# A change to a kernel

A Trainium2 kernel in Tile. Each change is traced through the code before it is run; then its result is given, and at the end why.

## The inputs

From the reference program:

~~~python
D_MODEL = 1024
BATCH = 1
SEQ = 256
DEPTH = 2
DIFF_QK_DIM = 64
DIFF_V_DIM = 2 * DIFF_QK_DIM
N_DIFF_HEADS = (D_MODEL // 2) // DIFF_V_DIM
DIFF_WIDTH = N_DIFF_HEADS * DIFF_V_DIM
SG_GROUP_DIM = 128
N_SG_GROUPS = (D_MODEL // 2) // SG_GROUP_DIM
SG_WIDTH = N_SG_GROUPS * SG_GROUP_DIM
MIX_WIDTH = DIFF_WIDTH + SG_WIDTH
CHUNK = 128
QK_COLS = N_DIFF_HEADS * 2 * DIFF_QK_DIM
IN_COLS = 2 * QK_COLS + DIFF_WIDTH + 2 * SG_WIDTH
ROPE_THETA = 10000.0
Q_BLOCK = 128
N_EXPERT_GROUPS = 4
EXPERTS_PER_GROUP = 8
N_EXPERTS = N_EXPERT_GROUPS * EXPERTS_PER_GROUP
TOP_K_IN_GROUP = 2
D_EXPERT = 512
DEEPNORM_ALPHA = (2.0 * DEPTH) ** 0.25
DEEPNORM_BETA = (8.0 * DEPTH) ** -0.25
LN_EPS = 1e-5
ADA_SCALE = 0.1
kernel_name = "hymba_diffattn_sgmlp_hmoe_deepnorm"
~~~

The reference program's inputs, by name, type and shape:

~~~text
x: float32 [1, 256, 1024]
c: float32 [1, 1024]
w_ada: float32 [2, 1024, 6144]
b_ada: float32 [2, 6144]
w_in: float32 [2, 1024, 2560]
lambda_q1: float32 [2, 64]
lambda_k1: float32 [2, 64]
lambda_q2: float32 [2, 64]
lambda_k2: float32 [2, 64]
subln_g: float32 [2, 128]
sg_ln_g: float32 [2, 4, 128]
sg_ln_b: float32 [2, 4, 128]
w_spatial: float32 [2, 4, 128, 128]
b_spatial: float32 [2, 4, 128]
w_out: float32 [2, 1024, 1024]
ln1_g: float32 [2, 1024]
ln1_b: float32 [2, 1024]
w_group: float32 [2, 1024, 4]
b_group: float32 [2, 4]
w_router: float32 [2, 4, 1024, 8]
b_router: float32 [2, 4, 8]
w_gate: float32 [2, 32, 1024, 512]
w_up: float32 [2, 32, 1024, 512]
w_down: float32 [2, 32, 512, 1024]
ln2_g: float32 [2, 1024]
ln2_b: float32 [2, 1024]
~~~

## The kernel

This version passes the check below. Parts that the changes do not touch are left out, as marked.

~~~python
import math
from contextlib import ExitStack
import concourse.bass as bass
import concourse.tile as tile
from concourse import mybir
from concourse._compat import with_exitstack
F32 = mybir.dt.float32
BF16 = mybir.dt.bfloat16
I32 = mybir.dt.int32
AF = mybir.ActivationFunctionType
ALU = mybir.AluOpType
AX = mybir.AxisListType
PSUM = bass.MemoryType.PSUM
P = 128
SLOTS = 64
RING = 16
UNCOND = 4
EPS = 1e-5
LNEXP = "natural_log_exp_and_others"
OFF = 1024.0
@with_exitstack
def kernel_body(
# ... lines 23 to 28 left out
):
    nc = tc.nc
    V, S, G, T = nc.vector, nc.scalar, nc.gpsimd, nc.tensor
    L = w_in.shape[0]
    D = x.shape[2]
    NT = x.shape[1]
    NTC = NT // P
    KD = D // P
    DE = w_gate.shape[3]
    KF = DE // P
    NE = w_gate.shape[1]
    NG = w_group.shape[2]
    EG = NE // NG
    NQ = NE // 4
    H = 4
    ALPHA = (2.0 * L) ** 0.25
    HALF = D // 2
    ctx.enter_context(tc.manual_schedule())
    ring = ctx.enter_context(tc.tile_pool(name="ring", bufs=1))
    const = ctx.enter_context(tc.tile_pool(name="const", bufs=1))
    small = ctx.enter_context(tc.tile_pool(name="small", bufs=2))
    rows = ctx.enter_context(tc.tile_pool(name="rows", bufs=2))
    pa = ctx.enter_context(tc.tile_pool(name="pa", bufs=2, space=PSUM))
    py = ctx.enter_context(tc.tile_pool(name="py", bufs=4, space=PSUM))
    pm = ctx.enter_context(tc.tile_pool(name="pm", bufs=2, space=PSUM))
    stream = []
    def add(key, src):
        stream.append((key, src))
    def add_k(keys_srcs):
        for hf in range(2):
            for key, w in keys_srcs:
                add(key + (hf,), w.rearrange("(p k) f -> p k f", k=KD)[:, 4 * hf:4 * hf + 4, :])
    def add_ada(l, qs):
        add_k([(("ada", l, q), w_ada[l][:, q * 512:(q + 1) * 512]) for q in qs])
    def add_in(l, secs):
        for s in secs:
            add_k([(("in", l, s), w_in[l][:, s * 512:(s + 1) * 512])])
    def add_out(l):
        for hf in (1, 0):
            for h in range(2):
                add(("out", l, h, hf), w_out[l][hf * 512:(hf + 1) * 512, h * 512:(h + 1) * 512]
                    .rearrange("(k p) f -> p k f", p=P))
    def add_experts(l):
        for e in range(0, NE, 2):
            for nm, w in (("gate", w_gate), ("up", w_up)):
                add_k([((nm, l, e + j), w[l, e + j]) for j in (0, 1)])
            for h in range(2):
                for j in (0, 1):
                    add(("down", l, e + j, h), w_down[l, e + j][:, h * 512:(h + 1) * 512]
                        .rearrange("(k p) f -> p k f", p=P))
    Q_, K_, V_, U_, VS_ = 0, 1, 2, 3, 4
# ... lines 80 to 95 left out
    slots = [ring.tile([P, 4 * 512], F32, tag=f"w{i}", name=f"w{i}") for i in range(RING)]
    held = {}
# ... lines 98 to 113 left out
    def done(*keys):
        done_keys.update(keys)
        while pos["done"] < len(stream) and stream[pos["done"]][0] in done_keys:
            held.pop(stream[pos["done"]][0])
            pos["done"] += 1
        pump()
    cT = const.tile([P, KD], F32, name="cT")
    nc.sync.dma_start(cT, c.rearrange("o (p k) -> (o p) k", k=KD))
    X = const.tile([P, NTC, KD, P], F32, name="X")
    hT = const.tile([P, KD, NT], F32, name="hT")
    def Xn(tci, half=None):
        v = X[:, tci] if half is None else X[:, tci, :, half * 64:(half + 1) * 64]
        return v.rearrange("t k p -> t p k")
    badac = const.tile([P, L, 6, KD], F32, name="badac")
    nc.sync.dma_start(badac, b_ada.rearrange("l (s p k) -> p l s k", s=6, k=KD))
    cos = const.tile([P, NTC, 32], F32, name="cos")
    nc.sync.dma_start(cos, rope_cos.rearrange("(c p) f -> p c f", p=P))
    sin = const.tile([P, NTC, 32], F32, name="sin")
    nc.sync.dma_start(sin, rope_sin.rearrange("(c p) f -> p c f", p=P))
    pump(6)
    for tci in range(NTC):
        nc.sync.dma_start(hT.rearrange("p k t -> p (k t)")[:, tci * D:(tci + 1) * D], x[0, tci * P:(tci + 1) * P, :])
    pump()
    ident = const.tile([P, P], F32, name="ident")
    G.memset(ident, 0.0)
    G.affine_select(ident, ident, pattern=[[-1, P]], base=0, channel_multiplier=1,
                    compare_op=ALU.not_equal, fill=1.0)
    identb = const.tile([P, P], BF16, name="identb")
    V.tensor_copy(identb, ident)
    maskb = const.tile([P, P], BF16, name="maskb")
    G.memset(maskb, 0.0)
    G.affine_select(maskb, maskb, pattern=[[-1, P]], base=0, channel_multiplier=1,
                    compare_op=ALU.is_ge, fill=-3.0e37)
    onesb = const.tile([P, P], BF16, name="onesb")
    G.memset(onesb, 1.0)
    upper = const.tile([P, P], BF16, name="upper")
    G.memset(upper, 1.0)
    G.affine_select(upper, upper, pattern=[[1, P]], base=0, channel_multiplier=-1,
                    compare_op=ALU.is_gt, fill=0.0)
    ones = const.tile([1, P], F32, name="ones")
    G.memset(ones, 1.0)
    iota = const.tile([P, SLOTS], F32, name="iota")
    G.iota(iota, pattern=[[1, SLOTS]], base=-int(OFF), channel_multiplier=0,
           allow_small_or_imprecise_dtypes=True)
    desc = const.tile([P, 8], F32, name="desc")
    G.iota(desc, pattern=[[-1, 8]], base=8, channel_multiplier=0, allow_small_or_imprecise_dtypes=True)
    onec = const.tile([P, 1], F32, name="onec")
    G.memset(onec, 1.0)
    dma = G.dma_start
    lncol = const.tile([P, 4, L, KD], F32, name="lncol")
    assert L == 2
    R_LN1G, R_LN1B, R_LN2G, R_LN2B, R_ADA, R_SG, R_BS, R_RT, NROW = 0, 2, 4, 6, 8, 12, 14, 15, 16
    rw3 = const.tile([P, D], BF16, name="rw3")
    pick3 = const.tile([P, 32], BF16, name="pick3")
    pick = const.tile([P, 32], F32, name="pick")
    V.tensor_tensor(pick, ident[:, 0:32], ident[:, 64:96], op=ALU.add)
    V.tensor_tensor(pick3, pick, ident[:, 96:128], op=ALU.add)
    four = const.tile([NROW, 4, 32], F32, name="four")
    V.tensor_copy(four, ident[0:NROW, 0:32].unsqueeze(1).to_broadcast([NROW, 4, 32]))
    rws = const.tile([NROW, 1], F32, name="rws")
    G.memset(rws, ALPHA)
    for r in (R_LN2G + L - 1, R_LN2B + L - 1):
        G.affine_select(rws, rws, pattern=[[0, 1]], base=-r, channel_multiplier=1,
                        compare_op=ALU.not_equal, fill=1.0)
    G.affine_select(rws, rws, pattern=[[0, 1]], base=R_ADA - 1, channel_multiplier=-1,
                    compare_op=ALU.is_ge, fill=1.0)
    sublnc = const.tile([P, L], F32, name="sublnc")
    selg = const.tile([P, 2], F32, name="selg")
    for i in range(2):
        V.tensor_tensor(selg[:, i:i + 1], ident[:, 64 * i:64 * i + 1], ident[:, 64 * i + 32:64 * i + 33], op=ALU.add)
    wrs = [const.tile([P, KD, NG + NE], F32, name=f"wr{l}") for l in range(L)]
    wTs = [const.tile([P, 4, P], F32, name=f"wT{l}") for l in range(L)]
    lam = const.tile([P, L], F32, name="lam")
    stage = {}
    def lam_init(l):
        return 0.8 - 0.6 * math.exp(-0.3 * l)
    def setup_loads(fp):
        rw = fp.tile([NROW, D], F32, tag="zu", name="rw")
# ... lines 192 to 205 left out
        lst = fp.tile([1, 4, L * 64], F32, tag="aT", name="lamst")
# ... lines 207 to 209 left out
        for l in range(L):
            wsp = fp.tile([P, 4, P], F32, tag="e", name=f"wsp{l}")
# ... lines 212 to 217 left out
        for l in range(L):
            st = fp.tile([P, 3 * P], F32, tag="aT", name=f"rst{l}")
# ... lines 220 to 225 left out
    def setup_compute():
        for l in range(L):
            wsp = stage.pop(("w", l))
            ps = pm.tile([P, 4, P], F32, tag="m", name=f"wTps{l}")
# ... lines 230 to 234 left out
        sm = const.tile([1, 2, L], F32, name="lamsm")
        V.tensor_reduce(sm, lst[:, 0::2, :].rearrange("o v (l f) -> o v l f", l=L), axis=AX.X, op=ALU.add)
        ex = const.tile([1, 2, L], F32, name="lamex")
        S.activation(ex, sm, AF.Exp)
        lr = const.tile([1, L], F32, name="lamrow")
# ... lines 240 to 242 left out
        ps = pm.tile([P, 512], F32, tag="m", name="lamps")
        T.matmul(ps[:, 0:L], ones, lr, start=True, stop=True)
        V.tensor_copy(lam, ps[:, 0:L])
    def split_rows(fp):
        rw = stage.pop("rw")
        V.tensor_scalar_mul(rw, rw, rws)
        for c0 in (0, 512):
            cs = slice(c0, c0 + 512)
            ps = pm.tile([P, 512], F32, tag="m", name="rwps")
# ... lines 252 to 254 left out
            r1 = fp.tile([P, 512], F32, tag="t2", name="rwr")
# ... lines 256 to 258 left out
            V.tensor_copy(rw3[96:P, cs], r1[96:P])
    def spread(ps, r, c0, n, start, stop):
        T.matmul(ps, pick3[:, r:r + 1].to_broadcast([P, ps.shape[0]]), rw3[:, c0:c0 + n], start=start, stop=stop)
    csl = const.tile([P, KD], F32, name="csl")
    S.activation(csl, cT, AF.Silu)
    csw = const.tile([P, KD, 32], F32, name="csw")
    V.tensor_copy(csw, csl.unsqueeze(2).to_broadcast([P, KD, 32]))
    S.preload_act_table_set(LNEXP)
    modc = const.tile([P, L, 4, KD], F32, name="modc")
    def ada_add(l, first, raw):
        src = 0 if first == 0 else 3
        V.tensor_tensor(modc[:, l, first:first + 2, :], raw, badac[:, l, src:src + 2, :], op=ALU.add)
    def ada_cols(l, first, base, pool):
        ps = pa.tile([P, 512], F32, tag="a", name=f"ada{l}_{base}")
# ... lines 273 to 278 left out
        r = pool.tile([P, 512], F32, tag="t2", name=f"adar{l}_{first}")
        S.copy(r, ps)
        raw = small.tile([P, 2, KD], F32, tag="adaraw", name=f"adaraw{l}_{first}")
        for k0 in (0, 4):
            tp = pm.tile([64, 4, 2, 2, 32], F32, tag="m", name="adaT")
# ... lines 284 to 289 left out
    def ada_cols_first(l, first, base, pool, x_in):
        raw = small.tile([P, 2, KD], F32, tag="adaraw", name=f"adaraw{l}_{first}")
        for q in range(4):
            ps = pa.tile([P, 512], F32, tag="a", name=f"ada{l}_{base}_{q}")
            for hf in range(2):
                w = held["ada", l, base + q, hf]
                for j in range(4):
                    T.matmul(ps[32 * j:32 * j + 32], csw[:, 4 * hf + j, :], w[:, j, :],
                             start=(hf == 0), stop=(hf == 1))
                done(("ada", l, base + q, hf))
            r = pool.tile([P, 512], F32, tag="t2", name=f"adar{l}_{first}_{q}")
            S.copy(r, ps)
            h = q % 2
            if q == 2:
                x_in()
            for k0 in (0, 4):
                tp = pm.tile([64, 4, 4, 32], F32, tag="m", name="adaT")
                for k in range(4):
                    T.transpose(tp[:, k].rearrange("p j c -> p (j c)"), r[:, k0 + k::KD], ident)
                V.tensor_reduce(raw[64 * h:64 * h + 64, q // 2, k0:k0 + 4], tp[:, :, :, 0], axis=AX.X, op=ALU.add)
        ada_add(l, first, raw)
    def gate_sum(l, base, which):
        ps = pa.tile([P, 512], F32, tag="a", name=f"gate{l}_{base}")
        for i in range(2):
            spread(ps[64 * i:64 * i + 32], R_ADA + 2 * l + which // 3, i * 512, 512, True, False)
        for k in range(0, KD, 2):
            for i in range(2):
                w = held["ada", l, base + i, k // 4]
                for j in range(2):
                    p0 = 64 * i + 32 * j
                    T.matmul(ps[p0:p0 + 32], csw[:, k + j, :], w[:, (k + j) % 4, :],
                             start=(k == 0 and j == 1), stop=(k == KD - 2))
            if k % 4 == 2:
                done(*[("ada", l, base + i, k // 4) for i in range(2)])
        return ps
    def gate_copy(l, which, ps, pool):
        r = pool.tile([P, 512], F32, tag="t2", name=f"gr{l}_{which}")
        S.copy(r, ps)
        return r
    def gate_finish(l, which, ps, pool, r=None):
        if r is None:
            r = gate_copy(l, which, ps, pool)
        full = rows.tile([P, D], F32, tag="row", name=f"gt{l}_{which}")
        for h in range(2):
            ps2 = pm.tile([P, 512], F32, tag="m", name="gtps")
            T.matmul(ps2, selg[:, h:h + 1].to_broadcast([P, P]), r, start=True, stop=True)
            S.activation(full[:, h * 512:(h + 1) * 512], ps2, AF.Identity, bias=onec)
        return full
    def rescale_step(h, r, op):
        ps = pm.tile([P, 512], F32, tag="m", name="rsps")
        spread(ps, r, h * 512, 512, True, True)
        for tci in range(NTC):
            V.tensor_tensor(Xn(tci, h), Xn(tci, h), ps.rearrange("t (p k) -> t p k", k=KD), op=op)
    def rescale(rg, rb):
        for h in range(2):
            rescale_step(h, rg, ALU.mult)
            rescale_step(h, rb, ALU.add)
    def affine_cols(l, sub):
        gc = small.tile([P, KD], F32, tag=f"gc{sub}", name=f"gc{l}_{sub}")
        bc = small.tile([P, KD], F32, tag=f"bc{sub}", name=f"bc{l}_{sub}")
        sh, sc = modc[:, l, 2 * sub, :], modc[:, l, 2 * sub + 1, :]
        V.tensor_scalar_add(gc, sc, 1.0)
        if sub == 0 and l == 0:
            V.tensor_copy(bc, sh)
            return gc, bc
        g, b = (lncol[:, 0, l], lncol[:, 1, l]) if sub else (lncol[:, 2, l - 1], lncol[:, 3, l - 1])
        V.tensor_tensor(bc, b, gc, op=ALU.mult)
        V.tensor_tensor(bc, bc, sh, op=ALU.add)
        V.tensor_tensor(gc, gc, g, op=ALU.mult)
        return gc, bc
    def rstd_of(dst, v, scale, shape, nm):
        ve = small.tile(shape, F32, tag="rs_v" + nm, name="rsv")
        V.tensor_scalar(ve, v, scale, EPS, op0=ALU.mult, op1=ALU.add)
        y = small.tile(shape, F32, tag="rs_y" + nm, name="rsy")
        S.activation(y, ve, AF.Ln)
        S.activation(y, y, AF.Exp, scale=-0.5)
        t = small.tile(shape, F32, tag="rs_t" + nm, name="rst")
        if shape[1] == 1:
            V.scalar_tensor_tensor(t, y, ve, y, op0=ALU.mult, op1=ALU.mult)
        else:
            V.tensor_tensor(t, y, y, op=ALU.mult)
            V.tensor_tensor(t, t, ve, op=ALU.mult)
        V.tensor_scalar(t, t, -0.5, 1.5, op0=ALU.mult, op1=ALU.add)
        V.tensor_tensor(dst, y, t, op=ALU.mult)
    def mean_rstd(st):
        mv = small.tile([P, 2], F32, tag="mv", name="mv")
        V.bn_aggr(mv, st)
        rs = small.tile([P, 1], F32, tag="rs", name="rs")
        rstd_of(rs, mv[:, 1:2], 1.0, [P, 1], "ln")
        return mv[:, 0:1], rs
    def normalise(tci):
        st = small.tile([P, 2, 6], F32, tag="bnst", name="bnst")
        flat = X[:, tci].rearrange("t k p -> t (k p)")
        for h in range(2):
            V.bn_stats(st[:, h, :], flat[:, h * 512:(h + 1) * 512])
        mu, rs = mean_rstd(st)
        V.tensor_scalar(flat, flat, mu, rs, op0=ALU.subtract, op1=ALU.mult)
    def normalise_psum(tci, ps):
        st = small.tile([P, 2, 6], F32, tag="bnst", name="bnst")
        for h in range(2):
            V.bn_stats(st[:, h, :], ps[h])
        mu, rs = mean_rstd(st)
        nm = small.tile([P, 1], F32, tag="nm", name="nm")
        V.scalar_tensor_tensor(nm, mu, -1.0, rs, op0=ALU.mult, op1=ALU.mult)
        S.activation(Xn(tci, 1), ps[1].rearrange("t (p k) -> t p k", k=KD), AF.Identity, scale=rs, bias=nm)
        V.tensor_scalar(Xn(tci, 0), ps[0].rearrange("t (p k) -> t p k", k=KD), mu, rs,
                        op0=ALU.subtract, op1=ALU.mult)
    def make_hT(gc, bc, tci):
        for kk in range(0, KD, 4):
            ps = pm.tile([P, 4, P], F32, tag="m", name="hTps")
            for k in range(4):
                T.transpose(ps[:, k, :], X[:, tci, kk + k, :], ident)
            for i in range(4):
                k = kk + i
                dst = hT[:, k, tci * P:(tci + 1) * P]
                if kk == 0:
                    V.tensor_scalar(dst, ps[:, i, :], gc[:, k:k + 1], bc[:, k:k + 1], op0=ALU.mult, op1=ALU.add)
                else:
                    S.activation(dst, ps[:, i, :], AF.Identity, scale=gc[:, k:k + 1], bias=bc[:, k:k + 1])
    def section(l, s, tci):
        ps = pa.tile([P, 512], F32, tag="a", name=f"sec{l}_{s}_{tci}")
        for k in range(KD):
            T.matmul(ps, hT[:, k, tci * P:(tci + 1) * P], held["in", l, s, k // 4][:, k % 4, :],
                     start=(k == 0), stop=(k == KD - 1))
            if tci == NTC - 1 and k % 4 == 3:
                done(("in", l, s, k // 4))
        return ps
    def mixing(l, fp, y_prev):
        gc, bc = affine_cols(l, 0)
        if l > 0:
            gsum1 = gate_sum(l, 4, 2)
            normalise_psum(0, y_prev[0])
        for tci in range(NTC):
            make_hT(gc, bc, tci)
            if tci == 0:
                if l > 0:
                    normalise_psum(1, y_prev[1])
# ... lines 427 to 432 left out
        qk = fp.tile([P, 2, H, NT], F32, tag="qk", name="qk")
        wT = wTs[l]
        rq = {}
        def rope(ps, which, tci):
            pv = ps.rearrange("t (m h f) -> t m h f", h=2, f=32)
            a = fp.tile([P, 8, 2, 32], F32, tag="t2", name="ropea")
            b = fp.tile([P, 8, 2, 32], F32, tag="t2", name="ropeb")
# ... lines 440 to 448 left out
        def qk_T(which, tci):
            a = rq.pop((which, tci))
            ps = pm.tile([P, H, P], F32, tag="m", name="qkTps")
            for h in range(H):
                T.transpose(ps[:, h, :], a[:, h * P:(h + 1) * P], ident)
            S.copy(qk[:, which, :, tci * P:(tci + 1) * P], ps)
        zv = fp.tile([P, NTC, 512], F32, tag="zv", name="zv")
        def vs_part(tci):
            ps = section(l, VS_, tci)
            S.activation(zv[:, tci, :], ps, AF.Gelu)
        def vs_norm():
            mv = small.tile([P, NTC, 4, 2], F32, tag="sgmv", name="sgmv")
            for tci in range(NTC):
                for g in range(4):
                    st = small.tile([P, 6], F32, tag="sgst", name="sgst")
                    V.bn_stats(st, zv[:, tci, g * P:(g + 1) * P])
                    V.bn_aggr(mv[:, tci, g, :], st)
            rs = small.tile([P, NTC, 4], F32, tag="sgrs", name="sgrs")
            rstd_of(rs.rearrange("p c g -> p (c g)"), mv[:, :, :, 1].rearrange("p c g -> p (c g)"), 1.0,
                    [P, NTC * 4], "sg")
            for tci in range(NTC):
                for g in range(4):
                    z = zv[:, tci, g * P:(g + 1) * P]
                    V.tensor_scalar(z, z, mv[:, tci, g, 0:1], rs[:, tci, g:g + 1], op0=ALU.subtract, op1=ALU.mult)
            for c0, op in ((0, ALU.mult), (512, ALU.add)):
                ps = pm.tile([P, 512], F32, tag="m", name="sgps")
                spread(ps, R_SG + l, c0, 512, True, True)
                for tci in range(NTC):
                    V.tensor_tensor(zv[:, tci, :], zv[:, tci, :], ps, op=op)
        kcols = [(0, P), (P, 3 * P)]
        es = {}
        def scores(h):
            s_ps = [py.tile([P, 512], F32, tag="s", name=f"s{h}_{m}") for m in range(2)]
# ... lines 482 to 489 left out
            mx = small.tile([P, 2, 2], F32, tag="mx", name="mx")
            e = fp.tile([P, 2, 3 * P], F32, tag="e", name=f"e{h}")
            sm = small.tile([P, 2, 2], F32, tag="smx", name="smx")
# ... lines 493 to 511 left out
        def a_T(h):
            e = es.pop(h)
            ps = pm.tile([P, 3, P], F32, tag="m", name="aTps")
            for i in range(3):
                T.transpose(ps[:, i, :], e[:, 0, i * P:(i + 1) * P], ident)
            t = fp.tile([P, 3, P], F32, tag="aT", name=f"aT{h}")
            V.tensor_copy(t, ps)
            aTs[h] = t
        def att(qc, vv):
            o_ps = pa.tile([P, 512], F32, tag="a", name=f"att{qc}")
            ov = o_ps.rearrange("t (h d) -> t h d", h=H)
            for h in range(H):
                vh = slice(h * P, (h + 1) * P)
                if qc == 0:
                    T.matmul(ov[:, h, :], aTs[h][:, 0, :], vv[:, 0, vh], start=True, stop=True)
                else:
                    T.matmul(ov[:, h, :], aTs[h][:, 1, :], vv[:, 0, vh], start=True, stop=False)
                    T.matmul(ov[:, h, :], aTs[h][:, 2, :], vv[:, 1, vh], start=False, stop=True)
            return ov
        def att_norm(ov, qc):
            ss = small.tile([P, H], F32, tag="attss", name="attss")
            at = fp.tile([P, H, P], F32, tag="t2", name=f"at{qc}")
            for h in range(H):
                S.activation(at[:, h, :], ov[:, h, :], AF.Square, accum_out=ss[:, h:h + 1])
            rs = small.tile([P, H], F32, tag="attrs", name="attrs")
            rstd_of(rs, ss, 1.0 / P, [P, H], "at")
            V.tensor_tensor(at, ov, rs.unsqueeze(2).to_broadcast([P, H, P]), op=ALU.mult)
            return at
        def att_T(qc, at):
            ps = pm.tile([P, H, P], F32, tag="m", name="attT")
            for h in range(H):
                T.transpose(ps[:, h, :], at[:, h, :], ident)
            V.tensor_scalar(cat[:, :, qc * P:(qc + 1) * P], ps, sublnc[:, l:l + 1], 1.0 - lam_init(l),
                            op0=ALU.mult, op1=ALU.mult)
        def spatial():
            for n in range(NTC):
                ps = py.tile([P, 512], F32, tag="s", name="mix")
                spread(ps, R_BS, l * 512, 512, True, True)
                for g in range(4):
                    T.matmul(ps[:, g * P:(g + 1) * P], zv[:, n, g * P:(g + 1) * P], wT[:, g, :],
                             start=False, stop=True, skip_group_check=True)
                zn = zu[:, :, n * P:(n + 1) * P]
                V.tensor_tensor(zn, zn, ps.rearrange("c (g t) -> c g t", g=4), op=ALU.mult)
        def u_part(g):
            ps = pa.tile([P, 512], F32, tag="a", name=f"u{g}")
            for k in range(KD):
                T.matmul(ps[:, 0:NT], held["in", l, U_, k // 4][:, k % 4, g * P:(g + 1) * P], hT[:, k, :],
                         start=(k == 0), stop=(k == KD - 1))
                if g == 3 and k % 4 == 3:
                    done(("in", l, U_, k // 4))
            S.activation(zu[:, g, :], ps[:, 0:NT], AF.Gelu)
# ... lines 563 to 568 left out
        zu = fp.tile([P, 4, NT], F32, tag="zu", name="zu")
# ... lines 570 to 579 left out
        u_part(0)
        if l > 0:
            for h in range(2):
                for r, op in ((R_LN2G, ALU.mult), (R_LN2B, ALU.add)):
                    ps = pm.tile([P, 512], F32, tag="m", name="rsps")
                    spread(ps, r + l - 1, h * 512, 512, True, True)
                    row = fp.tile([P, 512], F32, tag="t2", name="rsrow")
                    S.copy(row, ps)
                    for tci in range(NTC):
                        G.tensor_tensor(Xn(tci, h), Xn(tci, h), row.rearrange("t (p k) -> t p k", k=KD), op=op)
        vs_norm()
        u_part(1)
        u_part(2)
# ... lines 593 to 599 left out
        vv = fp.tile([P, NTC, 512], F32, tag="zv", name="vv")
# ... lines 601 to 611 left out
        cat = fp.tile([P, H, NT], F32, tag="qk", name="cat")
        ovs = [att(qc, vv) for qc in range(2)]
        o_ps = [[py.tile([P, 512], F32, tag="s", name=f"wo{tci}{h}") for h in range(2)] for tci in range(NTC)]
        def wo(tci, h, hf):
            w = held["out", l, h, hf]
            for kk in range(4):
                T.matmul(o_ps[tci][h], (cat, zu)[hf][:, kk, tci * P:(tci + 1) * P], w[:, kk, :],
                         start=(hf == 1 and kk == 0), stop=(hf == 0 and kk == 3))
            if tci == NTC - 1:
                done(("out", l, h, hf))
        for tci in range(NTC):
# ... lines 623 to 626 left out
        for tci in range(NTC):
# ... lines 628 to 631 left out
    def residual(tci, h, ps, gt, pool):
        t = pool.tile([P, 512], F32, tag="t2", name="res")
        V.tensor_tensor(t, ps, gt[:, h * 512:(h + 1) * 512], op=ALU.mult)
        xv = Xn(tci, h)
        V.tensor_tensor(xv, xv, t.rearrange("t (p k) -> t p k", k=KD), op=ALU.add)
    def one_hot_max(lg, n, nm):
        shape = [P, NTC, n]
        m = small.tile([P, NTC, 1], F32, tag="ohm" + nm, name="ohm" + nm)
        V.tensor_reduce(m, lg, axis=AX.X, op=ALU.max)
        oh = small.tile(shape, F32, tag="oh" + nm, name="oh" + nm)
        V.tensor_tensor(oh, lg, m.to_broadcast(shape), op=ALU.is_equal)
        V.tensor_tensor(oh, oh, desc[:, 0:n].unsqueeze(1).to_broadcast(shape), op=ALU.mult)
        f = small.tile([P, NTC, 1], F32, tag="ohf" + nm, name="ohf" + nm)
        V.tensor_reduce(f, oh, axis=AX.X, op=ALU.max)
        V.tensor_tensor(oh, oh, f.to_broadcast(shape), op=ALU.is_equal)
        return m, oh
    def routing(l, wr, fp):
        ada_cols(l, 2, 6, fp)
        gc, bc = affine_cols(l, 1)
        for tci in range(NTC):
            make_hT(gc, bc, tci)
        NL = NG + NE
        ps = pa.tile([P, 512], F32, tag="a", name="rt")
        lgp = ps[:, 0:NTC * NL].rearrange("p (c n) -> p c n", c=NTC)
        for tci in range(NTC):
            spread(lgp[:, tci], R_RT, l * NL, NL, True, False)
            for k in range(KD):
                T.matmul(lgp[:, tci], hT[:, k, tci * P:(tci + 1) * P], wr[:, k, :],
                         start=False, stop=(k == KD - 1))
        lg = small.tile([P, NTC, NL], F32, tag="lg", name="lg", bufs=1)
        V.tensor_copy(lg, lgp)
        gsum = gate_sum(l, 10, 5)
        gl = lg[:, :, 0:NG]
        gm, goh = one_hot_max(gl, NG, "g")
        gbs = [goh[:, tci, :].unsqueeze(2).to_broadcast([P, NG, EG]) for tci in range(NTC)]
        sh4 = [P, NTC, NG, EG]
        big = small.tile(sh4, F32, tag="big", name="big", bufs=1)
        for tci in range(NTC):
            V.tensor_tensor(big[:, tci], lg[:, tci, NG:].rearrange("p (g e) -> p g e", g=NG), gbs[tci], op=ALU.mult)
        sel = small.tile([P, NTC, EG], F32, tag="sel", name="sel")
# ... lines 672 to 675 left out
        both = small.tile([P, NTC, EG], F32, tag="both", name="both")
        V.tensor_tensor(both, o1, o2, op=ALU.add)
        mk = small.tile(sh4, BF16, tag="mk", name="mk")
        for tci in range(NTC):
            V.tensor_tensor(mk[:, tci], gbs[tci], both[:, tci, :].unsqueeze(1).to_broadcast([P, NG, EG]), op=ALU.mult)
        mkf = mk.rearrange("p c g e -> p c (g e)")
        ps3 = pa.tile([P, 512], F32, tag="a", name="rt3")
# ... lines 683 to 689 left out
        ge = small.tile([P, NTC, NG], F32, tag="ge", name="ge")
        V.tensor_tensor(ge, gl, gm.to_broadcast([P, NTC, NG]), op=ALU.subtract)
        S.activation(ge, ge, AF.Exp)
        d = small.tile([P, NTC, 1], F32, tag="dd", name="dd")
        V.tensor_tensor(d, m2, m1, op=ALU.subtract)
        S.activation(d, d, AF.Exp)
        posm = small.tile([P, NTC, NE], F32, tag="posm", name="posm")
        V.scalar_tensor_tensor(posm, mkf, -OFF, pos_ps, op0=ALU.mult, op1=ALU.add)
        def rest(pool):
            gp = small.tile([P, NTC, 1], F32, tag="gp", name="gp")
            V.tensor_reduce(gp, ge, axis=AX.X, op=ALU.add)
            V.reciprocal(gp, gp)
            w1 = small.tile([P, NTC, 1], F32, tag="w1", name="w1")
# ... lines 703 to 705 left out
            w2 = small.tile([P, NTC, 1], F32, tag="w2", name="w2")
# ... lines 707 to 710 left out
            comb = small.tile(sh4, F32, tag="comb", name="comb")
# ... lines 712 to 714 left out
            counts[l] = small.tile([1, NE], I32, tag="cn", name="cn")
            V.tensor_copy(counts[l], cnt_ps[0:1, :])
            ovc = small.tile([P, NTC, NE], F32, tag="ovc", name="ovc")
            V.tensor_scalar(ovc, pos_ps, float(SLOTS), None, op0=ALU.is_ge)
            V.tensor_tensor(ovc, ovc, combf, op=ALU.mult)
            cm = small.tile([P, 1], F32, tag="cm", name="cm")
            V.tensor_reduce(cm, cnt_ps, axis=AX.X, op=ALU.max)
            ci = small.tile([P, 1], I32, tag="ci", name="ci")
# ... lines 723 to 725 left out
    def experts(l, gc, bc, posm, rest, gsum, mp):
        Gs, Ws, XTs = {}, {}, {}
        def selection(q):
            g = mp.tile([P, NTC, 4 * SLOTS], F32, tag="G", name=f"G{q}")
            for tci in range(NTC):
                sh = [P, 4, SLOTS]
                V.tensor_tensor(g[:, tci, :].rearrange("p (e s) -> p e s", s=SLOTS), iota.unsqueeze(1).to_broadcast(sh),
                                posm[:, tci, 4 * q:4 * q + 4].unsqueeze(2).to_broadcast(sh), op=ALU.is_equal)
            Gs[q] = g
        def weights(q):
            w = mp.tile([P, NTC, 4 * SLOTS], F32, tag="W", name=f"W{q}")
            for tci in range(NTC):
                sh = [P, 4, SLOTS]
                V.tensor_tensor(w[:, tci, :].rearrange("p (e s) -> p e s", s=SLOTS),
                                Gs[q][:, tci, :].rearrange("p (e s) -> p e s", s=SLOTS),
                                comb[:, tci, 4 * q:4 * q + 4].unsqueeze(2).to_broadcast(sh), op=ALU.mult)
            Ws[q] = w
        def gather(q):
            g = Gs[q]
            for j in range(2):
                XTs[2 * q + j] = mp.tile([P, KD, P], F32, tag="XT", name=f"XT{2 * q + j}", bufs=3)
            for kk in range(0, KD, 2):
                ps = pm.tile([P, 2, 2, P], F32, tag="m", name="gps")
# ... lines 749 to 761 left out
        y = [[py.tile([P, 512], F32, tag="s", name=f"y{tci}{h}") for h in range(2)] for tci in range(NTC)]
        wts, eos = {}, {}
        def proj(i, nm):
            xt = XTs[i]
            ps = pa.tile([P, 512], F32, tag="a", name=f"{nm}{i}")
            for k in range(KD):
                for j in range(2):
                    T.matmul(ps[64 * j:64 * j + 64], xt[:, k, 64 * j:64 * j + 64],
                             held[nm, l, 2 * i + j, k // 4][:, k % 4, :], start=(k == 0), stop=(k == KD - 1))
                if k % 4 == 3:
                    done(*[(nm, l, 2 * i + j, k // 4) for j in range(2)])
            return ps
        def scatter(i, tci):
            wt, eo = (wts.pop(i), eos.pop(i)) if tci == NTC - 1 else (wts[i], eos[i])
            for h in range(2):
                T.matmul(y[tci][h], wt[:, tci, :], eo[:, h, :],
                         start=(i == 0), stop=(i == NE // 2 - 1))
        def add_x():
            for tci in range(NTC):
                for h in range(2):
                    T.matmul(y[tci][h], ident, Xn(tci, h), start=False, stop=False)
        def w_T(i):
            w = Ws[i // 2]
            ps = pm.tile([P, NTC, P], F32, tag="m", name="wtps")
            for tci in range(NTC):
                T.transpose(ps[:, tci, :], w[:, tci, (i % 2) * P:(i % 2 + 1) * P], ident)
            t = mp.tile([P, NTC, P], F32, tag="wt", name=f"wt{i}", bufs=1)
            S.copy(t, ps)
            wts[i] = t
# ... lines 791 to 793 left out
        comb, ovc, ci = rest(mp)
        gt2 = None
        weights(0)
        for i in range(NE // 2):
            gps = proj(i, "gate")
            sg = mp.tile([P, 512], F32, tag="sg", name=f"sg{i}", bufs=1)
# ... lines 800 to 806 left out
            a = mp.tile([P, 512], F32, tag="a", name=f"act{i}", bufs=1)
# ... lines 808 to 810 left out
            if i > 0:
                scatter(i - 1, 0)
            ps = pm.tile([P, KF, P], F32, tag="m", name="atps")
            for kk in range(KF):
                T.transpose(ps[:, kk, :], a[:, kk * P:(kk + 1) * P], ident)
            aT = mp.tile([P, KF, P], F32, tag="aT", name=f"eaT{i}", bufs=1)
            V.tensor_copy(aT, ps)
            if i > 0:
                scatter(i - 1, 1)
            w_T(i)
            if i % 2 == 1 and i // 2 + 1 < NQ:
                weights(i // 2 + 1)
            eo = mp.tile([P, 2, 512], F32, tag="eo", name=f"eo{i}", bufs=1)
            for h in range(2):
                ps = pm.tile([P, 512], F32, tag="m", name="dps")
                for kk in range(KF):
                    for j in range(2):
                        T.matmul(ps[64 * j:64 * j + 64], aT[:, kk, 64 * j:64 * j + 64],
                                 held["down", l, 2 * i + j, h][:, kk, :],
                                 start=(kk == 0), stop=(kk == KF - 1))
                V.tensor_tensor(eo[:, h, :], ps, gt2[:, h * 512:(h + 1) * 512], op=ALU.mult)
                done(*[("down", l, 2 * i + j, h) for j in range(2)])
            eos[i] = eo
            if i == NE // 2 - 3:
                rescale(R_LN1G + l, R_LN1B + l)
                if l + 1 == L:
                    for nm, r in (("g", R_LN2G), ("b", R_LN2B)):
                        if nm == "g":
                            fin[nm] = rows.tile([P, D], F32, tag="row", name="fing")
                        else:
                            fin[nm] = mp.tile([P, D], F32, tag="fin", name="finb", bufs=1)
                        for h in range(2):
                            ps = pm.tile([P, 512], F32, tag="m", name="finps")
                            spread(ps, r + l, h * 512, 512, True, True)
                            S.copy(fin[nm][:, h * 512:(h + 1) * 512], ps)
            if i == NE // 2 - 2:
                add_x()
        S.preload_act_table_set(LNEXP)
        for tci in range(NTC):
            scatter(NE // 2 - 1, tci)
        return y, ovc, ci, gt2
    def spill(l, ovc, ci, gt, y, mp):
        n = nc.values_load(ci[0:1, 0:1], min_val=0, max_val=NT)
        with tc.If(n > SLOTS):
            for tci in range(NTC):
                for h in range(2):
                    V.tensor_copy(Xn(tci, h), y[tci][h].rearrange("t (p k) -> t p k", k=KD))
            with tc.For_i(0, NE, 1) as e:
                for kk in range(KF):
                    f0 = kk * P
                    wg = mp.tile([P, KD, P], F32, tag="XT", name="ovg", bufs=3)
                    G.dma_start(wg, w_gate[l][bass.ds(e, 1), :, f0:f0 + P].rearrange(
                        "o (p k) f -> p (o k) f", k=KD))
                    wu = mp.tile([P, KD, P], F32, tag="XT", name="ovu", bufs=3)
                    G.dma_start(wu, w_up[l][bass.ds(e, 1), :, f0:f0 + P].rearrange(
                        "o (p k) f -> p (o k) f", k=KD))
                    wd = mp.tile([P, D], F32, tag="eo", name="ovd", bufs=1)
                    G.dma_start(wd, w_down[l][bass.ds(e, 1), f0:f0 + P, :].rearrange("o p f -> p (o f)"))
                    gps = pa.tile([P, 512], F32, tag="a", name="ovgp")
                    ups = pa.tile([P, 512], F32, tag="a", name="ovup")
                    for ps, w in ((gps, wg), (ups, wu)):
                        for k in range(KD):
                            T.matmul(ps[:, 0:NT], w[:, k, :], hT[:, k, :], start=(k == 0), stop=(k == KD - 1))
                    aT = mp.tile([P, NT], F32, tag="sg", name="ova", bufs=1)
                    S.activation(aT, gps[:, 0:NT], AF.Silu)
                    V.tensor_tensor(aT, aT, ups[:, 0:NT], op=ALU.mult)
                    for tci in range(NTC):
                        for h in range(2):
                            T.matmul(y[tci][h], aT[:, tci * P:(tci + 1) * P], wd[:, h * 512:(h + 1) * 512],
                                     start=(kk == 0), stop=(kk == KF - 1))
                for tci in range(NTC):
                    for h in range(2):
                        t = mp.tile([P, 512], F32, tag="t2", name="ovt")
                        V.tensor_scalar_mul(t, y[tci][h], ovc[:, tci, bass.ds(e, 1)])
                        V.tensor_tensor(t, t, gt[:, h * 512:(h + 1) * 512], op=ALU.mult)
                        xv = Xn(tci, h)
                        V.tensor_tensor(xv, xv, t.rearrange("t (p k) -> t p k", k=KD), op=ALU.add)
            for tci in range(NTC):
                for h in range(2):
                    T.matmul(y[tci][h], ident, Xn(tci, h), start=True, stop=True)
    y = None
    fin = {}
    for l in range(L):
        with tc.tile_pool(name=f"front{l}", bufs=2) as fp0:
            class FP:
                bufs = {"t2": 3, "qk": 1, "zv": 1, "e": 2, "aT": 4, "zu": 1}
                def tile(self, shape, dt, tag, name, bufs=None):
                    return fp0.tile(shape, dt, tag=tag, name=name + f"_{l}", bufs=bufs or self.bufs[tag])
            fp = FP()
            if l == 0:
                setup_loads(fp)
                def x_in():
                  for tci in range(NTC):
                    xn = hT.rearrange("p k t -> p (k t)")[:, tci * D:(tci + 1) * D]
                    (V.tensor_copy if tci else S.copy)(X[:, tci], xn.rearrange("t (p k) -> t k p", k=KD))
                ada_cols_first(0, 0, 0, fp, x_in)
            mixing(l, fp, y)
            gc, bc, posm, rest, gsum = routing(l, wrs[l], fp)
        with tc.tile_pool(name=f"moe{l}", bufs=2) as mp0:
            class MP:
                bufs = {"t2": 1, "G": 1, "W": 1}
                def tile(self, shape, dt, tag, name, bufs=None):
                    return mp0.tile(shape, dt, tag=tag, name=name + f"_{l}", bufs=bufs or self.bufs[tag])
            mp = MP()
            y, ovc, ci, gt2 = experts(l, gc, bc, posm, rest, gsum, mp)
            spill(l, ovc, ci, gt2, y, mp)
            S.preload_act_table_set(LNEXP)
            if l + 1 == L:
                for tci in range(NTC):
                    st = small.tile([P, 2, 6], F32, tag="bnst", name="bnst")
                    for h in range(2):
                        V.bn_stats(st[:, h, :], y[tci][h])
                    mu, rs = mean_rstd(st)
                    for h in range(2):
                        o = mp.tile([P, 512], F32, tag=("sg", "a")[h], name=f"o{tci}{h}", bufs=1)
                        c0 = slice(h * 512, (h + 1) * 512)
                        V.scalar_tensor_tensor(o, y[tci][h], mu, fin["g"][:, c0], op0=ALU.subtract, op1=ALU.mult)
                        V.scalar_tensor_tensor(o, o, rs, fin["b"][:, c0], op0=ALU.mult, op1=ALU.add)
                        (nc.sync if h else S).dma_start(out[0, tci * P:(tci + 1) * P, c0], o)
_INS = ['x', 'c', 'w_ada', 'b_ada', 'w_in', 'lambda_q1', 'lambda_k1', 'lambda_q2', 'lambda_k2', 'subln_g',
        'sg_ln_g', 'sg_ln_b', 'w_spatial', 'b_spatial', 'w_out', 'ln1_g', 'ln1_b', 'w_group', 'b_group',
        'w_router', 'b_router', 'w_gate', 'w_up', 'w_down', 'ln2_g', 'ln2_b']
_OUTS = [((1, 256, 1024), 'float32')]
def _rope_tables(seq, dim):
    import numpy as _np
    inv = 1.0 / (_np.float32(10000.0) ** (_np.arange(0, dim, 2, dtype=_np.float32) / _np.float32(dim)))
    ang = _np.arange(seq, dtype=_np.float32)[:, None] * inv[None, :].astype(_np.float32)
    return _np.cos(ang).astype(_np.float32), _np.sin(ang).astype(_np.float32)
def kernel(**inputs):
# ... lines 940 to 946 left out
    def take(name, a):
        arrays[f"in_{name}_dram"] = a
        args.append(nc.dram_tensor(f"in_{name}_dram", a.shape, _mybir.dt.from_np(a.dtype),
                                   kind="ExternalInput").ap())
# ... lines 951 to 955 left out
    for i, (shape, dtype) in enumerate(_OUTS):
        args.append(nc.dram_tensor(f"out_{i}_dram", shape, _mybir.dt.from_np(_np.dtype(dtype)),
# ... lines 958 to 963 left out
~~~

## The check

Each version is built for the chip and then run in the instruction-level simulator with its race detector on. The run must end, and the outputs must be finite and agree with the reference within bounds. A version can fail by a data race, a semaphore race, a deadlock, NaN or inf, wrong values, a read of memory that it has not written, or a refusal by the build. The simulator fills memory that was never written with NaN and refuses most reads of bytes that still belong to an earlier tile. Tile gives a tile its slot at its first write; tiles of one tag take their slots in the order in which the code first writes them, while other ready work may be reordered; a deadlock over slots is found when the kernel is built. The race detector takes semaphore waits and drains, with what follows from them, as order. Queue order serves between TensorE's matmuls and transposes, except in the row-tile case below; on another engine it does not order a compute instruction's write after an earlier compute instruction's read, whatever the distance. It also counts as data races, when nothing orders them, two engines on one PSUM bank and 32-partition quadrant, reads included; two matmuls from different row tiles of one tiling mode into one bank and quadrant; and two Pool instructions in which different Q7 cores both read or both write the same 16 partitions, the cores being counted from each operand's start partition. A wait on an engine's compute instruction covers its earlier compute instructions. Most reads of SBUF or PSUM bytes last written under another tensor's name are refused, padding included.

## Change 1, to the kernel above

~~~diff
--- before.py
+++ after.py
@@ -384,10 +384,8 @@
             V.bn_stats(st[:, h, :], flat[:, h * 512:(h + 1) * 512])
         mu, rs = mean_rstd(st)
         V.tensor_scalar(flat, flat, mu, rs, op0=ALU.subtract, op1=ALU.mult)
-    def normalise_psum(tci, ps):
-        st = small.tile([P, 2, 6], F32, tag="bnst", name="bnst")
-        for h in range(2):
-            V.bn_stats(st[:, h, :], ps[h])
+    def normalise_psum(tci, ps, st):
+        V.bn_stats(st[:, 1, :], ps[1])
         mu, rs = mean_rstd(st)
         nm = small.tile([P, 1], F32, tag="nm", name="nm")
         V.scalar_tensor_tensor(nm, mu, -1.0, rs, op0=ALU.mult, op1=ALU.mult)
@@ -414,16 +412,16 @@
             if tci == NTC - 1 and k % 4 == 3:
                 done(("in", l, s, k // 4))
         return ps
-    def mixing(l, fp, y_prev):
+    def mixing(l, fp, y_prev, sts):
         gc, bc = affine_cols(l, 0)
         if l > 0:
             gsum1 = gate_sum(l, 4, 2)
-            normalise_psum(0, y_prev[0])
+            normalise_psum(0, y_prev[0], sts[0])
         for tci in range(NTC):
             make_hT(gc, bc, tci)
             if tci == 0:
                 if l > 0:
-                    normalise_psum(1, y_prev[1])
+                    normalise_psum(1, y_prev[1], sts[1])
                 q0 = section(l, Q_, 0)
                 if l > 0:
                     gt1 = gate_finish(l, 2, gsum1, fp)
@@ -456,7 +454,7 @@
         def vs_part(tci):
             ps = section(l, VS_, tci)
             S.activation(zv[:, tci, :], ps, AF.Gelu)
-        def vs_norm():
+        def vs_stats():
             mv = small.tile([P, NTC, 4, 2], F32, tag="sgmv", name="sgmv")
             for tci in range(NTC):
                 for g in range(4):
@@ -466,6 +464,8 @@
             rs = small.tile([P, NTC, 4], F32, tag="sgrs", name="sgrs")
             rstd_of(rs.rearrange("p c g -> p (c g)"), mv[:, :, :, 1].rearrange("p c g -> p (c g)"), 1.0,
                     [P, NTC * 4], "sg")
+            return mv, rs
+        def vs_norm(mv, rs):
             for tci in range(NTC):
                 for g in range(4):
                     z = zv[:, tci, g * P:(g + 1) * P]
@@ -577,6 +577,7 @@
         qk_T(1, 1)
         vs_part(1)
         S.preload_act_table_set(LNEXP)
+        mv, rs = vs_stats()
         u_part(0)
         if l > 0:
             for h in range(2):
@@ -587,8 +588,8 @@
                     S.copy(row, ps)
                     for tci in range(NTC):
                         G.tensor_tensor(Xn(tci, h), Xn(tci, h), row.rearrange("t (p k) -> t p k", k=KD), op=op)
-        vs_norm()
         u_part(1)
+        vs_norm(mv, rs)
         u_part(2)
         u_part(3)
         S.preload_act_table_set(LNEXP)
@@ -652,12 +653,20 @@
             make_hT(gc, bc, tci)
         NL = NG + NE
         ps = pa.tile([P, 512], F32, tag="a", name="rt")
-        lgp = ps[:, 0:NTC * NL].rearrange("p (c n) -> p c n", c=NTC)
+        for k in range(0, KD, 2):
+            for j in range(2):
+                T.matmul(ps[64 * j:64 * j + NL, 0:NT], wr[:, k + j, :], hT[:, k + j, :],
+                         start=(k == 0), stop=(k == KD - 2))
+        lgT = fp.tile([P, NT], F32, tag="zu", name="lgT")
+        V.tensor_copy(lgT[0:NL], ps[0:NL, 0:NT])
+        S.copy(lgT[64:64 + NL], ps[64:64 + NL, 0:NT])
+        ps2 = pa.tile([P, 512], F32, tag="a", name="rt2")
+        lgp = ps2[:, 0:NTC * NL].rearrange("p (c n) -> p c n", c=NTC)
         for tci in range(NTC):
             spread(lgp[:, tci], R_RT, l * NL, NL, True, False)
-            for k in range(KD):
-                T.matmul(lgp[:, tci], hT[:, k, tci * P:(tci + 1) * P], wr[:, k, :],
-                         start=False, stop=(k == KD - 1))
+            for j in range(2):
+                T.matmul(lgp[:, tci], lgT[64 * j:64 * j + NL, tci * P:(tci + 1) * P],
+                         ident[64 * j:64 * j + NL, 64 * j:64 * j + NL], start=False, stop=(j == 1))
         lg = small.tile([P, NTC, NL], F32, tag="lg", name="lg", bufs=1)
         V.tensor_copy(lg, lgp)
         gsum = gate_sum(l, 10, 5)
@@ -771,9 +780,9 @@
                 if k % 4 == 3:
                     done(*[(nm, l, 2 * i + j, k // 4) for j in range(2)])
             return ps
-        def scatter(i, tci):
-            wt, eo = (wts.pop(i), eos.pop(i)) if tci == NTC - 1 else (wts[i], eos[i])
-            for h in range(2):
+        def scatter(i, tci, hs=(0, 1)):
+            wt, eo = wts[i], eos[i]
+            for h in hs:
                 T.matmul(y[tci][h], wt[:, tci, :], eo[:, h, :],
                          start=(i == 0), stop=(i == NE // 2 - 1))
         def add_x():
@@ -815,12 +824,22 @@
                 T.transpose(ps[:, kk, :], a[:, kk * P:(kk + 1) * P], ident)
             aT = mp.tile([P, KF, P], F32, tag="aT", name=f"eaT{i}", bufs=1)
             V.tensor_copy(aT, ps)
+            if i == NE // 2 - 1 and l + 1 == L:
+                for nm, r in ((0, R_LN2G), (1, R_LN2B)):
+                    fin[nm] = mp.tile([P, D], F32, tag="XT", name=f"fin{nm}", bufs=3)
+                    for h in range(2):
+                        ps = pa.tile([P, 512], F32, tag="a", name="finps")
+                        spread(ps, r + l, h * 512, 512, True, True)
+                        S.copy(fin[nm][:, h * 512:(h + 1) * 512], ps)
             if i > 0:
                 scatter(i - 1, 1)
+                wts.pop(i - 1)
+                eos.pop(i - 1)
             w_T(i)
             if i % 2 == 1 and i // 2 + 1 < NQ:
                 weights(i // 2 + 1)
             eo = mp.tile([P, 2, 512], F32, tag="eo", name=f"eo{i}", bufs=1)
+            eos[i] = eo
             for h in range(2):
                 ps = pm.tile([P, 512], F32, tag="m", name="dps")
                 for kk in range(KF):
@@ -830,26 +849,20 @@
                                  start=(kk == 0), stop=(kk == KF - 1))
                 V.tensor_tensor(eo[:, h, :], ps, gt2[:, h * 512:(h + 1) * 512], op=ALU.mult)
                 done(*[("down", l, 2 * i + j, h) for j in range(2)])
-            eos[i] = eo
+                if i == NE // 2 - 1:
+                    for tci in range(NTC):
+                        scatter(i, tci, (h,))
+                    if h == 0:
+                        sts = [small.tile([P, 2, 6], F32, tag="bnst", name=f"bnst{tci}") for tci in range(NTC)]
+                        for tci in range(NTC):
+                            V.bn_stats(sts[tci][:, 0, :], y[tci][0])
             if i == NE // 2 - 3:
                 rescale(R_LN1G + l, R_LN1B + l)
-                if l + 1 == L:
-                    for nm, r in (("g", R_LN2G), ("b", R_LN2B)):
-                        if nm == "g":
-                            fin[nm] = rows.tile([P, D], F32, tag="row", name="fing")
-                        else:
-                            fin[nm] = mp.tile([P, D], F32, tag="fin", name="finb", bufs=1)
-                        for h in range(2):
-                            ps = pm.tile([P, 512], F32, tag="m", name="finps")
-                            spread(ps, r + l, h * 512, 512, True, True)
-                            S.copy(fin[nm][:, h * 512:(h + 1) * 512], ps)
             if i == NE // 2 - 2:
                 add_x()
         S.preload_act_table_set(LNEXP)
-        for tci in range(NTC):
-            scatter(NE // 2 - 1, tci)
-        return y, ovc, ci, gt2
-    def spill(l, ovc, ci, gt, y, mp):
+        return y, sts, ovc, ci, gt2
+    def spill(l, ovc, ci, gt, y, sts, mp):
         n = nc.values_load(ci[0:1, 0:1], min_val=0, max_val=NT)
         with tc.If(n > SLOTS):
             for tci in range(NTC):
@@ -888,7 +901,8 @@
             for tci in range(NTC):
                 for h in range(2):
                     T.matmul(y[tci][h], ident, Xn(tci, h), start=True, stop=True)
-    y = None
+                V.bn_stats(sts[tci][:, 0, :], y[tci][0])
+    y, sts = None, None
     fin = {}
     for l in range(L):
         with tc.tile_pool(name=f"front{l}", bufs=2) as fp0:
@@ -904,7 +918,7 @@
                     xn = hT.rearrange("p k t -> p (k t)")[:, tci * D:(tci + 1) * D]
                     (V.tensor_copy if tci else S.copy)(X[:, tci], xn.rearrange("t (p k) -> t k p", k=KD))
                 ada_cols_first(0, 0, 0, fp, x_in)
-            mixing(l, fp, y)
+            mixing(l, fp, y, sts)
             gc, bc, posm, rest, gsum = routing(l, wrs[l], fp)
         with tc.tile_pool(name=f"moe{l}", bufs=2) as mp0:
             class MP:
@@ -912,21 +926,21 @@
                 def tile(self, shape, dt, tag, name, bufs=None):
                     return mp0.tile(shape, dt, tag=tag, name=name + f"_{l}", bufs=bufs or self.bufs[tag])
             mp = MP()
-            y, ovc, ci, gt2 = experts(l, gc, bc, posm, rest, gsum, mp)
-            spill(l, ovc, ci, gt2, y, mp)
+            y, sts, ovc, ci, gt2 = experts(l, gc, bc, posm, rest, gsum, mp)
+            spill(l, ovc, ci, gt2, y, sts, mp)
             S.preload_act_table_set(LNEXP)
             if l + 1 == L:
+                mr = []
                 for tci in range(NTC):
-                    st = small.tile([P, 2, 6], F32, tag="bnst", name="bnst")
-                    for h in range(2):
-                        V.bn_stats(st[:, h, :], y[tci][h])
-                    mu, rs = mean_rstd(st)
+                    V.bn_stats(sts[tci][:, 1, :], y[tci][1])
+                    mr.append(mean_rstd(sts[tci]))
+                for tci in range(NTC):
+                    mu, rs = mr[tci]
                     for h in range(2):
                         o = mp.tile([P, 512], F32, tag=("sg", "a")[h], name=f"o{tci}{h}", bufs=1)
-                        c0 = slice(h * 512, (h + 1) * 512)
-                        V.scalar_tensor_tensor(o, y[tci][h], mu, fin["g"][:, c0], op0=ALU.subtract, op1=ALU.mult)
-                        V.scalar_tensor_tensor(o, o, rs, fin["b"][:, c0], op0=ALU.mult, op1=ALU.add)
-                        (nc.sync if h else S).dma_start(out[0, tci * P:(tci + 1) * P, c0], o)
+                        V.scalar_tensor_tensor(o, y[tci][h], mu, fin[0][:, h * 512:(h + 1) * 512], op0=ALU.subtract, op1=ALU.mult)
+                        V.scalar_tensor_tensor(o, o, rs, fin[1][:, h * 512:(h + 1) * 512], op0=ALU.mult, op1=ALU.add)
+                        (nc.sync if h else S).dma_start(out[0, tci * P:(tci + 1) * P, h * 512:(h + 1) * 512], o)
 _INS = ['x', 'c', 'w_ada', 'b_ada', 'w_in', 'lambda_q1', 'lambda_k1', 'lambda_q2', 'lambda_k2', 'subln_g',
         'sg_ln_g', 'sg_ln_b', 'w_spatial', 'b_spatial', 'w_out', 'ln1_g', 'ln1_b', 'w_group', 'b_group',
         'w_router', 'b_router', 'w_gate', 'w_up', 'w_down', 'ln2_g', 'ln2_b']
~~~

### Trace

1. The hunks in the diff's order:
- `normalise_psum(tci, ps, st)`: takes a ready `bnst` tile and adds only half 1 from `ps[1]`.
- `mixing(l, fp, y_prev, sts)`: passes `sts[0]` and `sts[1]` on.
- `vs_norm` is split into `vs_stats` (tags `sgmv`, `sgst`, `sgrs`) and `vs_norm(mv, rs)`. Statistics now run before `u_part(0)`, normalisation after `u_part(1)`.
- `routing`: logits are first computed transposed into `ps[64 * j:64 * j + NL, 0:NT]` (tag `a`), copied to `lgT` (tag `zu`), then turned back into `ps2` with identity slices.
- `scatter`: gains `hs` and no longer pops. Pops move to the caller.
- The `fin` rows move to trip 15 and use tag `XT` in `mp`, with PSUM tag `a`.
- The last scatter moves inside the `dps` loop, with `sts` created after half 0.
- `spill`: refreshes `sts[tci][:, 0, :]`.
- The final norm uses `sts`, the list `mr`, `fin[0]` and `fin[1]`.

2. Statistics handover. In trip i = 15, h = 0, two `bnst` tiles are written on `[:, 0, :]` from `y[0][0]` and `y[1][0]`. `small` has bufs=2, so both live. The next printed `bnst` user is `normalise_psum` or the final norm, which writes `[:, 1, :]` of the same tiles before `V.bn_aggr(mv, st)`. Could `bn_aggr` read half a tile unwritten? Half 0 is written in `experts`, half 1 in the consumer, so all 12 values per partition are there. On a spill, `y` changes, and `V.bn_stats(sts[tci][:, 0, :], y[tci][0])` after the identity matmuls rewrites half 0. The values hold in both branches.

3. Scatter order. Sum `y[tci][h]` starts with `start=(i == 0)` and ends with `stop=(i == NE // 2 - 1)`, which is i = 15. Trip 1 issues scatter(0, 0) and scatter(0, 1), then pops 0. Trip 8 does the same for 7. Trip 15 does 14, pops it, then after `eo[:, 0, :]` is written issues (15, 0, h=0) and (15, 1, h=0), and after `eo[:, 1, :]` the h = 1 pair. `eos[i] = eo` now stands before the loop, so the lookup succeeds, and `wts[15]` comes from `w_T(15)` above. `add_x()` at trip 14 remains between start and stop. Each output gets 16 products once.

4. Is a PSUM bank shared while `V.bn_stats(..., y[tci][0])` runs? TensorE next writes `y[tci][1]` and a `dps` tile. Every `py` tile is [P, 512] F32, 2048 bytes, one whole bank, so the h = 0 and h = 1 banks differ. Reading after the h = 0 scatter is a tracked dependency between engines.

5. `fin` under tag `XT`, bufs=3. At trip 15 the up projection of XT15 is in lines left out, but proj(14) is past, so XT13 and XT14 are finished with and two slots can serve `fin[0]` and `fin[1]`. Both live through `spill`, leaving one `XT` slot there. `ovg` takes it, and `ovu` needs it again. Do they lock? `ovu`'s DMA waits for `ovg`'s readers, the eight matmuls into `gps`. Those need `ovg`, `hT` and a `pa` slot, none of which depends on `ovu`. TensorE can run them while Pool waits, provided the builder lets other ready work go ahead, which the check's text says. The next kk has the same shape with `ovu`'s matmuls first. No cycle shows, though the room is thin.

6. The `vs` split. `mv` and `rs` are each one tile per layer, read by the later `vs_norm`, with no second tile of those tags between. `zv` is raw until `vs_norm`, and `u_part` writes `zu` only. `spatial` uses normalised `zv` in later lines (its call is among lines left out, after `vs_norm` in the printed order of definitions and uses). Nothing here changes a value.

7. Routing, first product. NL = 4 + 32 = 36. For k = 0, j = 0: `wr[:, 0, :]` is [128, 36], `hT[:, 0, :]` is [128, 256], output partitions 0 to 35. j = 1 writes partitions 64 to 99. Trips k = 2, 4 add, and k = 6 stops. Contraction is over all 128 partitions, so both use a full row span. The Trainium skill's PSUM page says a start clears only the quadrants written: quadrants 0 and 1 for j = 0, 2 and 3 for j = 1. The two starts do not harm each other. Output 64 is a legal column position.

8. The two evacuations. `V.tensor_copy(lgT[0:NL], ps[0:NL, 0:NT])` reads quadrants 0 and 1 while `S.copy(lgT[64:64 + NL], ps[64:64 + NL, 0:NT])` reads 2 and 3 of the same bank. Different engines, disjoint quadrants: no bank conflict. `lgT` is 1024 bytes in a slot of `zu` that is 4096 bytes, and its predecessor `zu` was last read in `wo`. Rows 36 to 63 and 100 to 127 stay unwritten. The later reads take 0:36 and 64:100 only.

9. Routing, second product, per tci. First `spread(lgp[:, tci], R_RT, l * NL, NL, True, False)`: K = 128, output 128 partitions by 36 columns. Then j = 0: `lgT[0:36, ...]` as stationary, K = 36 at start partition 0, identity `[0:36, 0:36]`. Then j = 1: `lgT[64:100, ...]`, K = 36 at start partition 64, identity `[64:100, 64:100]`. Operand shapes are legal, [36, 128] by [36, 36]. Numerically the sum of even-k and odd-k halves plus bias is right if the matmuls are ordered, and tci = 1's start clears bits only after tci = 0's group is over.

10. Are j = 0 and j = 1 ordered? K = 36 does not fit 32 rows, so each takes a 64-row tile: j = 0 at row position 0, j = 1 at row position 64. Both have M = 128, so the tiling mode is the same, 64 by 128. Both write `lgp[:, tci]`: the same bank, all four quadrants, the same 36 columns. Between them no other instruction stands, only the loop step `for j in range(2)`. The Trainium skill's TensorE page has such tiles running concurrently, and its PSUM page states that two TensorE writes from different row tiles into one bank and quadrant raise a collision, or give silently wrong sums at few columns. Software has to keep them apart.

11. Could Tile add the wait? Its bank tracking leaves two TensorE instructions to queue order, which is enough except across row tiles. The pair has no other engine between, so no semaphore arises by transitivity either. The check's text says queue order does not serve across row tiles and counts this pair as a data race. The same pair recurs for tci = 1, and also in layer 1. The removed code had K = 128 for every k, one row tile, so it did not have this exposure.

12. Final norm. `mr` holds two `mv` and two `rs` tiles, both tags bufs=2, read before any third. The names `fin[0]` and `fin[1]` match the keys used in the loop `for nm, r in ((0, R_LN2G), (1, R_LN2B))`. Nothing stands out.

13. Weighing. The row-tile pair of steps 9 to 11 is on the path of every run and needs no particular schedule. The thin `XT` slots in `spill` are a lesser risk, of a build-time deadlock. Values and memory reads otherwise hold. The forecast is a data race in `routing`, at the two accumulating matmuls from `lgT[0:36]` and `lgT[64:100]` into one PSUM bank.

Verdict before the run: it fails with a data race (chance of passing: 7 in 100).

### Result

The version deadlocked.

~~~text
DeadlockException: Deadlock detected!
Tile ovg_1_9277 (needed by I-9260, BassTileConditionalBlock from kernel.py::867) is waiting for a slot of tag 'XT' of pool 'moe1' (bufs=3); only 2 of that tag's slots are held (by fin0_1_9195, fin1_1_9202), but this control-flow block can't start until as many are free as its body uses.
If the tiles on a line above must be live at the same time, raise bufs= for their tag or give some of them another tag.
  line 973, in kernel: with _tile.TileContext(nc) as tc:
~~~

## Trying a fix

Pool `moe1` has three `XT` slots, and `fin0_1_9195` and `fin1_1_9202` hold two of them. The `tc.If` block of `spill` needs slots for `ovg` and `ovu`, and the message says that a block cannot start until as many are free as its body uses. One is free. Both `fin` tiles are read after the block, in the final norm, so they are not released first. Step 5 reasoned slot by slot inside the body, which this rule forbids. The line with `tag="XT"` for `fin` set it off. The rows need homes that the body does not use: the free `row` slot beside `gt2`, and the one-slot `fin` tag of the original. Steps 9 to 11 name a second fault behind this one, so the patch also replaces the two row-tile products by one of 128 rows.

~~~diff
--- before.py
+++ after.py
@@ -658,14 +658,15 @@
                 T.matmul(ps[64 * j:64 * j + NL, 0:NT], wr[:, k + j, :], hT[:, k + j, :],
                          start=(k == 0), stop=(k == KD - 2))
-        lgT = fp.tile([P, NT], F32, tag="zu", name="lgT")
-        V.tensor_copy(lgT[0:NL], ps[0:NL, 0:NT])
-        S.copy(lgT[64:64 + NL], ps[64:64 + NL, 0:NT])
+        lgT = fp.tile([P, NT + NL], F32, tag="zu", name="lgT")
+        V.memset(lgT[:, 0:NT], 0.0)
+        V.tensor_tensor(lgT[:, NT:NT + NL], ident[:, 0:NL], ident[:, 64:64 + NL], op=ALU.add)
+        V.tensor_copy(lgT[0:NL, 0:NT], ps[0:NL, 0:NT])
+        S.copy(lgT[64:64 + NL, 0:NT], ps[64:64 + NL, 0:NT])
         ps2 = pa.tile([P, 512], F32, tag="a", name="rt2")
         lgp = ps2[:, 0:NTC * NL].rearrange("p (c n) -> p c n", c=NTC)
         for tci in range(NTC):
             spread(lgp[:, tci], R_RT, l * NL, NL, True, False)
-            for j in range(2):
-                T.matmul(lgp[:, tci], lgT[64 * j:64 * j + NL, tci * P:(tci + 1) * P],
-                         ident[64 * j:64 * j + NL, 64 * j:64 * j + NL], start=False, stop=(j == 1))
+            T.matmul(lgp[:, tci], lgT[:, tci * P:(tci + 1) * P], lgT[:, NT:NT + NL],
+                     start=False, stop=True)
         lg = small.tile([P, NTC, NL], F32, tag="lg", name="lg", bufs=1)
         V.tensor_copy(lg, lgp)
@@ -827,5 +828,8 @@
             if i == NE // 2 - 1 and l + 1 == L:
                 for nm, r in ((0, R_LN2G), (1, R_LN2B)):
-                    fin[nm] = mp.tile([P, D], F32, tag="XT", name=f"fin{nm}", bufs=3)
+                    if nm == 0:
+                        fin[nm] = rows.tile([P, D], F32, tag="row", name="fing")
+                    else:
+                        fin[nm] = mp.tile([P, D], F32, tag="fin", name="finb", bufs=1)
                     for h in range(2):
                         ps = pa.tile([P, 512], F32, tag="a", name="finps")
~~~

All three `XT` slots are free for `spill` once the experts end, and `row` plus `fin` take the space they took before the change. `lgT` grows to 1168 bytes inside a 4096-byte `zu` slot. Its unused rows are zero, and the summed identity slices add rows 0 to 35 and 64 to 99 in one full-height product, so no two row tiles meet. What remains is a further fault hidden by the build stop, in the moved scatter or statistics; none shows in the code. Chance of passing: 85 in 100.

The patched version passed the check.

The pass confirms that freeing `XT` ends the slot deadlock; the patched version was not run on a chip. It cures that fault and keeps `fin` at trip 15, giving up only the shared tag. The row-tile hunk passed with it, so no run tested the race of steps 9 to 11 or that hunk alone. Writing the `fin` rows after `spill(...)` is another place to mend, since only the final norm reads them.

## Why change 1 failed

Under this kernel's `tc.manual_schedule()`, a tile written before a `tc.If` block and read after it keeps its slot throughout, and by the message the block's slots must be free before it starts. Before the change, `fing` used tag `row` of `rows` and `finb` its own tag `fin`, so neither took an `XT` slot from the same `ovg` and `ovu` writes. Layer 0 allocates no `fin`.

On a chip. The build stops while the instructions are being ordered, so no program exists and nothing reaches a chip.

The trace in hindsight. Step 5 found the right place, then walked `ovg` and `ovu` one at a time through the last slot and wrote "No cycle shows", resting on other ready work going ahead. It did not ask whether the block must have its slots before it starts. Two live outside tiles plus at least two for the body, against `bufs=3`, give at least four against three. The walk also depended on reordering: in the code `ovu` is written before the matmuls that read `ovg`.

Step 13 ranked wrongly: a build deadlock comes before any race can be seen. The row-tile pair of steps 9 to 11 was never reached by a run, so the message neither confirms nor refutes it. The patched version does not have it: one matmul contracts all 128 rows of a zeroed `lgT` with the summed identity slices.

To carry over. When a tile is written before a `tc.If` block under a tag that the body also uses, the body does not use that tile itself, and its last reader stands after the block, add the slots that such tiles still hold when the block is to start to those the body uses and compare the sum with `bufs`. Rank a slot deadlock found at build ahead of any race.
